# Two-layer transformer forward pass: attention branches, HGRN, cross-attention, MLP, routed experts

A Trainium2 kernel in Tile, and a series of changes to it. Each change is traced through the code, then its result is given.

The kernel takes 256 tokens of width 2048 through two layers: attention branches that are mixed and followed by an MLP, then HGRN, pooling, cross-attention and a routed-expert stage. Each large weight matmul splits its operands into F32R `hi` and `lo` parts and, except for `cmp_w1`, adds three products into a PSUM tile of the `acc` tag (for the experts' `w_down`, of the `ms` tag), while `wtile` streams the weights through `raw`, `whi` and `wlo`. SBUF tiles share slots by tag, chiefly `S4` (29 slots of 1024 floats), `S2` (10 of 512) and `tiny` (16). The scheduler generates all semaphores from the tile accesses, and a tile gets its slot at its first write, in code order within its tag. Before some DMA loads `gated` copies one column into the tile, so that the first write waits for a chosen value.

## The inputs

The reference program's inputs, by name, type and shape:

~~~text
x: float32 [1, 256, 2048]
w_in: float32 [1, 2048, 11800]
cmp_pos: float32 [1, 2, 32, 128]
cmp_w1: float32 [1, 2, 4096, 256]
cmp_w2: float32 [1, 2, 256, 128]
swa_sinks: float32 [1, 8]
w_branch: float32 [1, 3, 1024, 2048]
w_out: float32 [1, 2048, 2048]
w_mlp_in: float32 [1, 2048, 8192]
w_mlp_out: float32 [1, 8192, 2048]
norm_mix: float32 [1, 2048]
norm_mlp: float32 [1, 2048]
norm_final: float32 [2048]
rel_bias: float32 [32, 24]
mem_2: float32 [1, 256, 2048]
norm_mix_2: float32 [1, 2048]
w_in_2: float32 [1, 2048, 5120]
pool_w_2: float32 [1, 4, 256, 256]
pool_scale_2: float32 [1, 1024]
hgrn_lb_logits_2: float32 [2, 1024]
hgrn_norm_2: float32 [1, 128]
w_out_2: float32 [1, 2048, 2048]
norm_xattn_2: float32 [1, 2048]
norm_mem_2: float32 [1, 2048]
xattn_wq_2: float32 [1, 2048, 2048]
xattn_wk_2: float32 [1, 2048, 2048]
xattn_wv_2: float32 [1, 2048, 2048]
xattn_wo_2: float32 [1, 2048, 2048]
norm_ffn_2: float32 [1, 2048]
router_group_2: float32 [1, 2048, 4]
router_expert_2: float32 [1, 2048, 16]
w_gate_2: float32 [1, 16, 2048, 512]
w_up_2: float32 [1, 16, 2048, 512]
w_down_2: float32 [1, 16, 512, 2048]
norm_final_2: float32 [2048]
~~~

## The kernel

This version passes the check below. Parts that the changes do not touch are left out, as marked.

~~~python
import math
from contextlib import ExitStack
import numpy as np
import concourse.bass as bass
import concourse.tile as tile
from concourse import mybir
F32 = mybir.dt.float32
F32R = mybir.dt.float32r
I32 = mybir.dt.int32
U8 = mybir.dt.uint8
AF = mybir.ActivationFunctionType
ALU = mybir.AluOpType
AX = mybir.AxisListType
PSUM = bass.MemoryType.PSUM
DRAM = bass.MemoryType.DRAM
D = 2048
S = 256
P = 128
HD = 128
KK = 2
CB = 512
EPS = 1e-6
TINY = 1e-30
NEG = -1e30
N_LEVELS = 8
def _blocks(w, cols=None):
    w = np.asarray(w)
    k, n = w.shape
    w = w.reshape(k // (P * KK), KK, P, n // CB, CB)
    return np.ascontiguousarray(w.transpose(3, 0, 2, 1, 4))
def _col(v):
    v = np.asarray(v).reshape(-1)
    return np.ascontiguousarray(v.reshape(-1, P).T)
def _nat(x):
    return np.ascontiguousarray(np.asarray(x).reshape(2, P, -1).transpose(1, 0, 2))
def _trans(x):
    x = np.asarray(x).reshape(S, -1).T
    return np.ascontiguousarray(x.reshape(-1, P, S).transpose(1, 0, 2))
def _bucket(dist):
    n = np.maximum(dist, 0)
    ratio = np.log(np.maximum(n, 1).astype(np.float32) / np.float32(16)) / np.float32(math.log(8.0))
    large = np.minimum(16 + (ratio * np.float32(16)).astype(np.int32), 31)
    return np.where(n < 16, n, large)
# ... lines 44 to 132 left out
class Operand:
    def __init__(self, alloc, kt, name, n=S):
        self.per = 1024 // n
        self.hi = [alloc([self.per, n], F32R, name + "h") for _ in range(kt // self.per)]
        self.lo = [alloc([self.per, n], F32R, name + "l") for _ in range(kt // self.per)]
    def at(self, k, ts):
        g, j = divmod(k, self.per)
        return self.hi[g][:, j, ts], self.lo[g][:, j, ts]
    def group(self, k0, n, ts):
        g, j = divmod(k0, self.per)
        return self.hi[g][:, j:j + n, ts], self.lo[g][:, j:j + n, ts]
def tile_model(ctx, tc, A, out, dbg=None, upto=99):
    nc = tc.nc
    sb = ctx.enter_context(tc.tile_pool(name="sb", bufs=1))
    ps = ctx.enter_context(tc.tile_pool(name="ps", bufs=1, space=PSUM))
    dr = ctx.enter_context(tc.tile_pool(name="dr", bufs=1, space=DRAM))
    V, SC, G, T = nc.vector, nc.scalar, nc.gpsimd, nc.tensor
    N_RAW, N_HI, N_LO, N_S4, N_S2 = 6, 4, 4, 29, 10
    N_GATHER = 4
    def s4(shape, dt=F32, name="s4"):
        return sb.tile([P] + shape, dt, tag="S4", bufs=N_S4, name=name)
    def s2(shape, dt=F32, name="s2"):
        assert int(np.prod(shape)) <= 512
        return sb.tile([P] + shape, dt, tag="S2", bufs=N_S2, name=name)
    def s1(shape, dt=F32, name="s1"):
        assert int(np.prod(shape)) <= 256
        return sb.tile([P] + shape, dt, tag="S1", bufs=4, name=name)
    def tiny(shape, dt=F32, name="tn", bufs=16):
        assert int(np.prod(shape)) <= 8
        return sb.tile([P] + shape, dt, tag="tiny", bufs=bufs, name=name)
    def keep(shape, name, dt=F32, p=P):
        return sb.tile([p] + shape, dt, tag="k_" + name, name=name)
    def const(name, eng=None, dt=F32):
        a = A[name]
        t = sb.tile(list(a.shape), dt, tag="k_" + name, name=name)
        (eng or nc.gpsimd).dma_start(t, a)
        return t
    def acc(name="acc"):
        return ps.tile([P, CB], F32, tag="acc", bufs=4, name=name)
    def misc(name="ms", dt=F32):
        return ps.tile([P, CB], dt, tag="ms", bufs=4, name=name)
    def bc(ap, n):
        return ap.unsqueeze(len(ap.shape)).to_broadcast(list(ap.shape) + [n])
    def row_all(name, off, n):
        a = A[name]
        return bass.AP(tensor=a.tensor, offset=a.offset + off, ap=[[0, P], [1, n]])
    def dump(name, ap):
        if dbg is not None and name in dbg:
            nc.sync.dma_start(dbg[name], ap)
    def wtile(src, shape, eng=None):
        raw = sb.tile([P] + shape, F32, tag="raw", bufs=N_RAW, name="raw")
        (eng or nc.sync).dma_start(raw, src)
        hi = sb.tile([P] + shape, F32R, tag="whi", bufs=N_HI, name="whi")
        SC.copy(hi, raw)
        lo = sb.tile([P] + shape, F32R, tag="wlo", bufs=N_LO, name="wlo")
        V.tensor_sub(lo, raw, hi.bitcast(F32))
        return hi, lo
    def mm3(o, x, wh, wl, first, last):
        xh, xl = x
        T.matmul(o, xh, wh, start=first, stop=False)
        T.matmul(o, xh, wl, start=False, stop=False)
        T.matmul(o, xl, wh, start=False, stop=last)
    TS = [slice(0, P), slice(P, 2 * P)]
    def dense_block(x, kt, src):
        p = [acc(), acc()]
        for kq in range(kt // KK):
            wh, wl = wtile(src[kq], [KK, CB])
            for k in range(KK):
                kk = kq * KK + k
                for t in range(2):
                    mm3(p[t], x.at(kk, TS[t]), wh[:, k], wl[:, k], kk == 0, kk == kt - 1)
        return p
    def split(dst, src, scale=None):
        h, l = dst
        if scale is None:
            SC.copy(h, src)
            V.tensor_sub(l, src, h.bitcast(F32))
        else:
            SC.mul(h, src, scale)
            V.scalar_tensor_tensor(l, src, scale, h.bitcast(F32), op0=ALU.mult, op1=ALU.subtract)
    def transposed(nat, n=4, mk=None):
        p = (mk or misc)("tp")
        for j in range(n):
            T.transpose(p[:, j * P:(j + 1) * P], nat[:, j * P:(j + 1) * P], ident)
        return p[:, :n * P].rearrange("p (j t) -> p j t", j=n)
    def operand(kt, name):
        return Operand(s4, kt, name)
    def norm_operand(dst, k0, t, nat, gain):
        p = transposed(nat)
        y = s2([4, P], name="gx")
        V.tensor_mul(y, p, bc(gain[:, k0:k0 + 4], P))
        split(dst.group(k0, 4, TS[t]), y)
    def sumsq(ss, t, j, src):
        sq = s2([CB], name="sq")
        SC.activation(sq, src, AF.Square, accum_out=ss[:, t, j:j + 1])
    def rstd_of(ss, n, name, m=2):
        v = keep([m], "rsv" + name)
        V.tensor_reduce(v, ss, op=ALU.add, axis=AX.X)
        return rstd_from(v, n, name, m)
    def rstd_from(v, n, name, m=2):
        r = keep([m], "rsr" + name)
        q = keep([m], "rsq" + name)
        V.tensor_scalar(v, v, 1.0 / n, EPS, op0=ALU.mult, op1=ALU.add)
        G.tensor_tensor(r, v, mhalf[:, 0:1].to_broadcast([P, m]), op=ALU.pow)
        V.tensor_mul(q, r, r)
        V.tensor_mul(q, q, v)
        V.tensor_scalar(q, q, -0.5, 1.5, op0=ALU.mult, op1=ALU.add)
        V.tensor_mul(r, r, q)
        return r
    def times(r, c, name):
        y = keep([r.shape[1]], name)
        V.tensor_scalar(y, r, c, None, op0=ALU.mult)
        return y
# ... lines 246 to 250 left out
    for c in range(4):
# ... lines 252 to 255 left out
        split(h1.group(4 * c, 4, slice(0, S)), xt)
    def gated(tiles, after):
        for tl in tiles:
            flat = tl.rearrange("p a b -> p (a b)") if len(tl.shape) == 3 else tl
            V.tensor_copy(flat[:, 0:1], after)
    def load_nat(name, eng, after=None):
        ts = []
        for nb in range(4):
            x = s4([2, CB], name="xn")
            if after is not None:
                gated([x], after)
            eng.dma_start(x, A[name][:, :, nb * CB:(nb + 1) * CB])
            ts.append(x)
        return ts
    def stats(tiles, name):
        ss = keep([2, 4], "ss" + name)
        for nb in range(4):
            for t in range(2):
                sumsq(ss, t, nb, tiles[nb][:, t])
        return rstd_of(ss, D, name)
    r1 = stats(load_nat("x_nat", nc.gpsimd), "n1")
    rq = times(r1, HD ** -0.5, "rq")
    rh = times(r1, 0.5, "rh")
    relb = const("rel_bias")
    oneh, mrow, brow = [s2([CB], name="b%d" % j) for j in range(3)]
    nc.gpsimd.dma_start(oneh[:32], A["c_onehot"])
    nc.gpsimd.dma_start(mrow[:24], A["c_maskrow"])
    pb = misc("pb")
    T.matmul(pb[:24, :], relb, oneh[:32], start=True, stop=True)
    V.tensor_add(brow[:24], pb[:24, :], mrow[:24])
    bdr = dr.tile([24, CB], F32, name="bdr")
    nc.gpsimd.dma_start(bdr, brow[:24])
    def bias_tile(h0, nh=4, j0=0, n=S, after=None):
        b = s4([nh, n], name="bias")
        if after is not None:
            gated([b], after)
        src = bass.AP(tensor=bdr.tensor, offset=bdr.offset + h0 * CB + 384 - j0 - n, ap=[[1, P], [CB, nh], [1, n]])
        nc.gpsimd.dma_start(b, src)
        return b
    def backward(b, h0, nh, c, n, step=1):
        base = b[:, h0, c:c + 1]
        return bass.AP(tensor=base.tensor, offset=base.offset,
                       ap=[list(base.ap[0]), [b.shape[2], nh], [-step, n]])
    def evac_nat(p, scale, mk=None):
        y = s2([CB], name="nat")
        SC.mul(y, p, scale)
        return y
    def block_T(p, dst, j0, scale):
        for t in range(2):
            tp = transposed(evac_nat(p[t], scale[:, t:t + 1]))
            V.tensor_copy(dst[:, j0:j0 + 4, TS[t]], tp)
    def evac_block(p, scale, name):
        y = s4([2, CB], name=name)
        for t in range(2):
            SC.mul(y[:, t], p[t], scale[:, t:t + 1])
        return y
    W = A["w_in"]
    akT = s4([4, S], name="akT")
    block_T(dense_block(h1, 16, W[0]), akT, 0, r1)
    def q_blocks(w, name):
        qs = []
        for j in range(2):
            q = s4([4, S], name=name)
            block_T(dense_block(h1, 16, w[j]), q, 0, rq)
            qs.append(q)
        return qs
    aqT = q_blocks(W[1:3], "aqT")
# ... lines 323 to 344 left out
    for ty in range(2):
# ... lines 346 to 380 left out
        if ty == 0:
            for k in range(2):
                T.matmul(po[:, :30], w2[:, 0, k], zT[:, k], start=k == 0, stop=k == 1)
            V.tensor_scalar(kcm.rearrange("p a b -> p (a b)"), po[:, :30], 0.5, None, op0=ALU.mult)
        else:
            ze = s2([2, 8, 16], name="ze")
            V.memset(ze, 0.0)
            for k in range(2):
                for kv in range(2):
                    src = zT[:, k, kv * 15:(kv + 1) * 15].unsqueeze(1).to_broadcast([P, 4, 15])
                    V.tensor_copy(ze[:, k, kv * 4:(kv + 1) * 4, 0:15], src)
            for k in range(2):
                T.matmul(po[:, :P], ze[:, k].rearrange("p a b -> p (a b)"), w2[:, 1, k], start=k == 0, stop=k == 1)
            V.tensor_mul(Vz, po[:, :P].unsqueeze(1).to_broadcast([P, 8, P]), bc(hm, P))
    def probs(qT, h0, kT, bias, t, gate=None, sink=None):
        nh = 4 if t == 0 else 2
        nk = P * (t + 1)
        Ps = []
        for b in range(4 // nh):
            hl = b * nh
            hh = h0 + hl
            sp = misc("sp")
            sv = sp.rearrange("p (h k) -> p h k", h=nh)
            for j in range(nh):
                T.matmul(sv[:, j], qT[:, hl + j, TS[t]], kT[:, :nk], start=True, stop=True)
            L = s2([nh, nk], name="L")
            V.tensor_add(L, sv, backward(bias, hl, nh, nk - 1, nk))
            nm = tiny([nh], name="nm")
            V.tensor_reduce(nm, L, op=ALU.max, axis=AX.X, negate=True)
            if sink is not None:
                V.tensor_tensor(nm, nm, sink[0][:, hh:hh + nh], op=ALU.min)
            sm = tiny([nh], name="sm")
            for j in range(nh):
                SC.activation(L[:, j], L[:, j], AF.Exp, bias=nm[:, j:j + 1], accum_out=sm[:, j:j + 1])
            if sink is not None:
                e = tiny([nh], name="es")
                V.tensor_add(e, sink[1][:, hh:hh + nh], nm)
                SC.activation(e, e, AF.Exp)
                V.tensor_add(sm, sm, e)
            V.tensor_scalar(sm, sm, TINY, None, op0=ALU.max)
            V.reciprocal(sm, sm)
            if gate is not None:
                V.tensor_mul(sm, sm, gate[:, hh:hh + nh])
            V.tensor_mul(L, L, bc(sm, nk))
            Ps.append(L)
        pt = s4([t + 1, CB], name="PT")
        for kb in range(t + 1):
            tp = misc("tp")
            for j in range(4):
                T.transpose(tp[:, j * P:(j + 1) * P], Ps[j // nh][:, j % nh, kb * P:(kb + 1) * P], ident)
            SC.copy(pt[:, kb], tp)
        return pt
    def pv(o, pt, v, t, first, last):
        for kb in range(t + 1):
            T.matmul(o, v[:, kb], pt[:, kb], start=first and kb == 0, stop=last and kb == t)
    def as4(p):
        return p.rearrange("p (j t) -> p j t", j=4)
# ... lines 438 to 441 left out
    for t in range(2):
# ... lines 443 to 446 left out
        L = s2([8, 16], name="Lc")
# ... lines 448 to 467 left out
        T.transpose(tp[:, :P], L.rearrange("p a b -> p (a b)"), ident)
        V.tensor_copy(ptc[:, t], tp[:, :P])
    for kv in range(2):
        h0 = 4 * kv
        for t in range(2):
            psel = probs(aqT[kv], h0, akT[:, kv], biases[kv], t, gate=agate[:, t, 1:24:3])
            pwin = probs(aqT[kv], h0, akT[:, 2 + kv], biases[kv], t, gate=agate[:, t, 2:24:3])
            o = misc("o")
            pv(o, psel, av[:, :, kv * P:(kv + 1) * P], t, True, False)
            pv(o, pwin, av[:, :, 256 + kv * P:256 + (kv + 1) * P], t, False, False)
            for j in range(4):
                T.matmul(o[:, j * P:(j + 1) * P], Vz[:, h0 + j], ptc[:, t], start=False, stop=j == 3)
            split(bra.group(h0, 4, TS[t]), as4(o))
    if dbg and "bra" in dbg:
        dump_op(nc, dbg["bra"], bra)
    if upto <= 1:
        return
    snk = keep([8], "snk")
    nc.gpsimd.dma_start(snk, row_all("sinks", 0, 8))
    nsnk = keep([8], "nsnk")
    V.tensor_scalar(nsnk, snk, -1.0, None, op0=ALU.mult)
    def plain_branch(w, h_off, name, sink=None):
        p = dense_block(h1, 16, w[0])
        kT = s4([2, S], name=name + "kT")
        v = s4([2, S], name=name + "v")
        for t in range(2):
            y = s2([S], name="nat")
            SC.mul(y, p[t][:, :S], r1[:, t:t + 1])
            SC.mul(v[:, t], p[t][:, S:], r1[:, t:t + 1])
            V.tensor_copy(kT[:, :, TS[t]], transposed(y, 2))
        qT = q_blocks(w[1:3], name + "q")
        op = operand(8, name)
        for kv in range(2):
            bias = bias_tile(h_off + 4 * kv, after=qT[kv][:, 0, 0:1])
            for t in range(2):
                pp = probs(qT[kv], 4 * kv, kT[:, kv], bias, t, sink=sink)
                o = misc("o")
                pv(o, pp, v[:, :, kv * P:(kv + 1) * P], t, True, True)
                split(op.group(4 * kv, 4, TS[t]), as4(o))
        return op
    brb = plain_branch(W[5:8], 8, "brb", sink=(nsnk, snk))
    brc = plain_branch(W[8:11], 16, "brc")
    for n, op in (("brb", brb), ("brc", brc)):
        if dbg and n in dbg:
            dump_op(nc, dbg[n], op)
    if upto <= 2:
        return
    mixed = [s4([2, CB], name="mixed") for _ in range(4)]
    mixT = None
    for m, op in enumerate((bra, brb, brc)):
        if m == 2:
            mixT = operand(16, "mixT")
        for nb in range(4):
            pg = dense_block(h1, 16, W[11 + 4 * m + nb])
            gate = []
            for t in range(2):
                g = s2([CB], name="mg")
                SC.activation(g, pg[t], AF.Tanh, scale=rh[:, t:t + 1])
                gate.append(g)
            py = dense_block(op, 8, A["w_branch"][m, nb])
            for t in range(2):
# ... lines 529 to 542 left out
    def residual_block(nb, p, ss, h, gain):
        for t in range(2):
            V.tensor_add(x[nb][:, t], x[nb][:, t], p[t])
            finish_block(nb, t, ss, h, gain)
    def finish_block(nb, t, ss, h, gain):
        sumsq(ss, t, nb, x[nb][:, t])
        norm_operand(h, 4 * nb, t, x[nb][:, t], gain)
    def dump_x(name):
        if dbg and name in dbg:
            for nb in range(4):
                nc.sync.dma_start(dbg[name][:, :, nb * CB:(nb + 1) * CB], x[nb])
# ... lines 554 to 560 left out
    def mlp_in(c):
        hid = operand(16, "hid")
        for nb in range(4):
            p = dense_block(h2, 16, A["w_mlp_in"][4 * c + nb])
            for t in range(2):
                y = s2([CB], name="hn")
                SC.activation(y, p[t], AF.Relu, scale=r2[:, t:t + 1])
                V.tensor_mul(y, y, y)
                split(hid.group(4 * nb, 4, TS[t]), transposed(y))
        return hid
    gain3 = const("norm_mix_2")
    h3 = None
    ssa, ssb = keep([2, 4], "ssa"), keep([2, 4], "ssb")
    hids = [mlp_in(0)]
    for c in range(4):
        if c < 3:
            hids.append(mlp_in(c + 1))
        if c == 3:
            h3 = operand(16, "h3")
        for nb in range(4):
            if c == 3:
                gf = s2([CB], name="gf")
                gated([gf], hids[3].hi[nb].bitcast(F32)[:, 0, 0:1])
                nc.gpsimd.dma_start(gf, row_all("norm_final_row", nb * CB, CB))
            p = dense_block(hids[c], 16, A["w_mlp_out"][c, nb])
            for t in range(2):
                xt = x[nb][:, t]
                V.tensor_add(xt, xt, p[t])
                if c == 3:
                    sumsq(ssa, t, nb, xt)
                    V.tensor_mul(xt, xt, gf)
                    sumsq(ssb, t, nb, xt)
                    norm_operand(h3, 4 * nb, t, xt, gain3)
    ra = rstd_of(ssa, D, "na")
    vb = keep([2], "vb")
    V.tensor_reduce(vb, ssb, op=ALU.add, axis=AX.X)
    V.tensor_mul(vb, vb, ra)
    V.tensor_mul(vb, vb, ra)
    rab = rstd_from(vb, D, "nb")
    V.tensor_mul(rab, rab, ra)
    dump_x("x2")
    if upto <= 5:
        return
    W = A["w_in_2"]
    rab_h = times(rab, 0.5, "rab_h")
    one = keep([1], "one")
    V.memset(one, 1.0)
    lev = s4([8, P], F32R, name="lev")
    lev8 = s2([4, P], F32R, name="lev8")
    for dst, k0 in ((lev, 0), (lev8, 8)):
        n = dst.shape[1]
        raw = s4([n, P], name="levraw")
        gated([raw], rab[:, 0:1])
        nc.gpsimd.dma_start(raw, A["c_levels"][:, k0:k0 + n])
        SC.copy(dst, raw)
    lmask = keep([N_LEVELS, P], "lmask", U8)
    lmf = s4([N_LEVELS, P], name="lmf")
    gated([lmf], rab[:, 0:1])
    nc.gpsimd.dma_start(lmf, A["c_levelmask"])
    V.tensor_copy(lmask, lmf)
    hgn = keep([P], "hgn")
    nc.gpsimd.dma_start(hgn, row_all("hgrn_norm_2", 0, P))
    mixT2 = operand(16, "mixT2")
    def hgrn_half(hb):
        l0, d, lm = [s2([CB], name="lb%d" % j) for j in range(3)]
        gated([l0, d], rab[:, 0:1])
        nc.gpsimd.dma_start(l0, row_all("hgrn_lb", hb * CB, CB))
        nc.gpsimd.dma_start(d, row_all("hgrn_lb", 1024 + hb * CB, CB))
        V.tensor_sub(d, d, l0)
        V.scalar_tensor_tensor(l0, d, -1.0, d, op0=ALU.mult, op1=ALU.max)
        SC.activation(l0, l0, AF.Exp, scale=-1.0)
        SC.activation(l0, l0, AF.Ln, bias=one)
        V.scalar_tensor_tensor(l0, d, 0.0, l0, op0=ALU.max, op1=ALU.add)
        V.tensor_sub(lm, d, l0)
        def b2(ap):
            return ap.unsqueeze(1).to_broadcast([P, 2, CB])
        f = evac_block(dense_block(h3, 16, W[2 + hb]), rab, "f")
        a = s4([2, CB], name="a")
        b = s4([2, CB], name="b")
        V.scalar_tensor_tensor(a, f, -1.0, f, op0=ALU.mult, op1=ALU.max)
        SC.activation(a, a, AF.Exp, scale=-1.0)
        SC.activation(a, a, AF.Ln, bias=one)
        V.scalar_tensor_tensor(a, f, 0.0, a, op0=ALU.min, op1=ALU.subtract)
        V.tensor_sub(f, a, f)
        V.tensor_add(f, f, b2(lm))
        SC.activation(f, f, AF.Exp)
        V.tensor_add(a, a, b2(d))
        V.scalar_tensor_tensor(b, a, -1.0, a, op0=ALU.mult, op1=ALU.max)
        SC.activation(b, b, AF.Exp, scale=-1.0)
        SC.activation(b, b, AF.Ln, bias=one)
        V.scalar_tensor_tensor(a, a, 0.0, b, op0=ALU.max, op1=ALU.add)
        V.tensor_sub(a, a, b2(l0))
        lf = (s4([2, CB], F32R, name="lfh"), s4([2, CB], F32R, name="lfl"))
        split(lf, a)
        def silu2(p, name):
            y = s4([2, CB], name=name)
            for t in range(2):
                th = s2([CB], name="th")
                SC.activation(th, p[t], AF.Tanh, scale=rab_h[:, t:t + 1])
                SC.mul(y[:, t], p[t], rab[:, t:t + 1])
                V.scalar_tensor_tensor(y[:, t], th, 1.0, y[:, t], op0=ALU.add, op1=ALU.mult)
            return y
# ... lines 663 to 673 left out
        for h in range(4):
# ... lines 675 to 678 left out
            for t in range(2):
                E = s4([8, P], name="E")
# ... lines 681 to 694 left out
                for half in range(2):
# ... lines 696 to 700 left out
                    for j in range(4):
                        V.copy_predicated(sc[:, t], lmask[:, 4 * half + j], sp[:, j * P:(j + 1) * P])
            sp = misc("ho")
            T.matmul(sp[:, :P], E0[0][:, 0], E0[1][:, 0], start=True, stop=True)
            V.tensor_copy(sc[:, 2], sp[:, :P])
            po = misc("o")
            T.matmul(po[:, 0:P], sc[:, 0], v[:, 0, hd], start=True, stop=True)
            T.matmul(po[:, P:2 * P], sc[:, 1], v[:, 1, hd], start=True, stop=False)
# ... lines 709 to 711 left out
        for t in range(2):
# ... lines 713 to 718 left out
            V.tensor_mul(o2[t], o2[t], bc(r, P))
            split(mixT2.group(8 + 4 * hb, 4, TS[t]), transposed(o2[t].rearrange("p a b -> p (a b)")), 0.5)
    for hb in range(2):
        hgrn_half(hb)
    u = [evac_block(dense_block(h3, 16, W[8 + j]), rab, "u") for j in range(2)]
    pws = keep([8], "pws")
    nc.gpsimd.dma_start(pws, A["pool_scale_2"])
    for g in range(4):
        band = s2([2, S], name="band")
        pw = s2([2, S], name="pw")
        gated([band, pw], u[g // 2][:, 0, 0:1])
        nc.gpsimd.dma_start(band, A["c_band"][:, :, g])
        nc.gpsimd.dma_start(pw, A["pool_w"][:, g])
        pp = misc("pp")
        for c in range(2):
            cc = 2 * (g % 2) + c
            for s in range(2):
                T.matmul(pp[:, c * S:(c + 1) * S], u[g // 2][:, s, cc * P:(cc + 1) * P], band[:, s],
                         start=s == 0, stop=s == 1)
        pT = s2([2, S], name="pT")
        V.tensor_copy(pT.rearrange("p a b -> p (a b)"), pp)
        po = misc("po")
        for dd in range(2):
            for c in range(2):
                T.matmul(po[:, dd * S:(dd + 1) * S], pw[:, c, dd * P:(dd + 1) * P], pT[:, c], start=c == 0, stop=c == 1)
        for dd in range(2):
            k = 2 * g + dd
            h, l = mixT2.at(k, slice(0, S))
            split((h, l), po[:, dd * S:(dd + 1) * S], pws[:, k:k + 1])
    if dbg and "mixT2" in dbg:
        dump_op(nc, dbg["mixT2"], mixT2)
    if upto <= 6:
        return
# ... lines 752 to 778 left out
    for j in range(4):
# ... lines 780 to 791 left out
        L = s2([2, S], name="xL")
        for t in range(2):
            SC.activation(L[:, t], sv[:, t], AF.Exp, bias=nm[:, t:t + 1], accum_out=sm[:, t:t + 1])
        V.reciprocal(sm, sm)
        V.tensor_mul(L, L, bc(sm, S))
        tp = misc("tp")
        for mb in range(2):
            for t in range(2):
                T.transpose(tp[:, mb * S + t * P:mb * S + (t + 1) * P], L[:, t, mb * P:(mb + 1) * P], ident)
        pT = s2([2, S], name="xPT")
        V.tensor_copy(pT.rearrange("p a b -> p (a b)"), tp)
        for b in range(2):
            po = misc("xo")
            for dd in range(2):
                d0 = (2 * b + dd) * P
                for mb in range(2):
                    T.matmul(po[:, dd * S:(dd + 1) * S], v[:, mb, d0:d0 + P], pT[:, mb], start=mb == 0, stop=mb == 1)
            split(oT.group(4 * j + 2 * b, 2, slice(0, S)), po.rearrange("p (a b) -> p a b", a=2))
    gain6 = const("norm_ffn_col")
    wr = s2([16, 20], name="wr")
    gated([wr], oT.hi[0].bitcast(F32)[:, 0, 0:1])
    nc.gpsimd.dma_start(wr, A["router"])
    ss6 = keep([2, 4], "ss6")
    hn = []
    prt = [misc("prt%d" % t) for t in range(2)]
    for nb in range(4):
        p = dense_block(oT, 16, A["xwo"][nb])
        gr = s2([CB], name="gr")
        gated([gr], oT.hi[nb].bitcast(F32)[:, 0, 0:1])
        nc.gpsimd.dma_start(gr, row_all("norm_ffn_2_row", nb * CB, CB))
        hn.append((s4([2, CB], F32R, name="hnh"), s4([2, CB], F32R, name="hnl")))
        for t in range(2):
            xt = x[nb][:, t]
            V.tensor_add(xt, xt, p[t])
            sumsq(ss6, t, nb, xt)
            y = s2([4, P], name="gx")
            V.tensor_mul(y, transposed(xt), bc(gain6[:, 4 * nb:4 * nb + 4], P))
            yn = s2([CB], name="gn")
            V.tensor_mul(yn, xt, gr)
            split((hn[nb][0][:, t], hn[nb][1][:, t]), yn)
            for j in range(4):
                k = 4 * nb + j
                T.matmul(prt[t][:, :20], y[:, j], wr[:, k], start=k == 0, stop=k == 15)
    r6 = rstd_of(ss6, D, "n6")
    dump_x("x4")
    if upto <= 8:
        return
    def small(shape, name):
        return keep(shape, "rt_" + name)
    down4 = const("c_down4")
    before = const("c_before")
    iota = const("c_iota")
    ones = keep([P], "ones")
    V.memset(ones, 1.0)
    dn = down4.unsqueeze(1).to_broadcast([P, 2, 4])
    def first_max(z, name):
        m = small([2], name + "m")
        V.tensor_reduce(m, z, op=ALU.max, axis=AX.X)
        o = small([2, 4], name + "o")
        V.tensor_tensor(o, z, bc(m, 4), op=ALU.is_equal)
        V.tensor_mul(o, o, dn)
        f = small([2], name + "f")
        V.tensor_reduce(f, o, op=ALU.max, axis=AX.X)
        V.tensor_tensor(o, o, bc(f, 4), op=ALU.is_equal)
        return m, o
    lg = small([2, 20], "lg")
    for t in range(2):
        V.tensor_scalar(lg[:, t], prt[t][:, :20], r6[:, t:t + 1], None, op0=ALU.mult)
    gm4, gs4 = small([2], "gm"), small([2], "gs")
    pg = small([2, 4], "pg")
# ... lines 862 to 880 left out
    V.tensor_mul(w1, w1, ptop)
    r6h, r62 = times(r6, 0.5, "r6h"), small([2], "r62")
    V.tensor_mul(r62, r6, r6h)
    V.tensor_mul(w1, w1, r62)
    V.tensor_mul(e2, e2, w1)
# ... lines 886 to 889 left out
    V.tensor_copy(comb[:, :, 4], r6h)
    pr = misc("pr")
    T.matmul(pr[:, 0:4], before, oh[:, 0], start=True, stop=True)
    T.matmul(pr[:, 4:8], before, oh[:, 1], start=True, stop=False)
    T.matmul(pr[:, 4:8], ones, oh[:, 0], start=False, stop=True)
    T.matmul(pr[:, 8:12], ones, oh[:, 0], start=True, stop=False)
    T.matmul(pr[:, 8:12], ones, oh[:, 1], start=False, stop=True)
    rk4, rank = small([2, 4], "rk4"), small([2], "rank")
    V.tensor_mul(rk4, pr[:, 0:8].rearrange("p (t g) -> p t g", t=2), oh)
    V.tensor_reduce(rank, rk4, op=ALU.add, axis=AX.X)
    def gather(slot0, members):
        n = len(members)
        N = n * P
        sel = [(s2 if n <= 4 else s4)([n, P], F32R, name="Pm") for _ in range(2)]
        for t in range(2):
            for m, member in enumerate(members):
                V.tensor_scalar(sel[t][:, m], iota[:, slot0:slot0 + P], rank[:, t:t + 1], member[:, t],
                                op0=ALU.is_equal, op1=ALU.mult)
        per = 1024 // N
        hi = [s4([per, N], F32R, name="hgh") for _ in range(16 // per)]
        lo = [s4([per, N], F32R, name="hgl") for _ in range(16 // per)]
        kb = CB // N
        for k0 in range(0, 16, kb):
            for part, op in ((0, hi), (1, lo)):
                pg = acc("pg")
                for j in range(kb):
                    b, c = divmod(k0 + j, 4)
                    for t in range(2):
                        T.matmul(pg[:, j * N:(j + 1) * N], hn[b][part][:, t, c * P:(c + 1) * P],
                                 sel[t].rearrange("p a b -> p (a b)"), start=t == 0, stop=t == 1)
                dst = op[k0 // per][:, k0 % per:k0 % per + kb].rearrange("p a b -> p (a b)")
                if part == 0:
                    SC.copy(dst, pg)
                else:
                    V.tensor_copy(dst, pg)
        got = []
        for m in range(n):
            tp = acc("tp")
            for t in range(2):
                T.transpose(tp[:, TS[t]], sel[t][:, m].bitcast(F32), ident)
            back = s1([2, P], F32R, name="back")
            V.tensor_copy(back.rearrange("p a b -> p (a b)"), tp[:, :S])
            pc = acc("pc")
            for t in range(2):
                T.matmul(pc[:, :5], sel[t][:, m].bitcast(F32), comb[:, t], start=t == 0, stop=t == 1)
            cs = tiny([5], name="cs")
            V.tensor_copy(cs, pc[:, :5])
            ms = slice(m * P, (m + 1) * P)
            got.append((lambda k, ms=ms: (hi[k // per][:, k % per, ms], lo[k // per][:, k % per, ms]), cs, back))
        return got
    def experts(hg, cs, back, weights, last=False):
        ya = [misc("ya") for _ in range(4)]
        for e in range(4):
            wg, wu, wd, eng = weights(e)
            pp = []
            for w in (wg, wu):
                p = acc("gu")
                for kq in range(8):
                    wh, wl = wtile(w[kq], [KK, CB], eng)
                    for k in range(KK):
                        kk = kq * KK + k
                        mm3(p, hg(kk), wh[:, k], wl[:, k], kk == 0, kk == 15)
                pp.append(p)
            sg, hid = s2([CB], name="sg"), s2([CB], name="hid")
            SC.activation(sg, pp[0], AF.Tanh, scale=cs[:, 4:5])
            V.scalar_tensor_tensor(hid, sg, 1.0, pp[0], op0=ALU.add, op1=ALU.mult)
            V.scalar_tensor_tensor(hid, hid, cs[:, e:e + 1], pp[1], op0=ALU.mult, op1=ALU.mult)
            hh, hl = s2([4, P], F32R, name="hh"), s2([4, P], F32R, name="hl")
            split((hh, hl), transposed(hid, 4, acc))
            for nb in range(4):
                for kq in range(2):
                    wh, wl = wtile(wd[nb, kq], [KK, CB], eng)
                    for k in range(KK):
                        kk = kq * KK + k
                        mm3(ya[nb], (hh[:, kk], hl[:, kk]), wh[:, k], wl[:, k],
                            e == 0 and kk == 0, e == 3 and kk == 3)
        for nb in range(4):
            yh, yl = s2([CB], F32R, name="yh"), s2([CB], F32R, name="yl")
            split((yh, yl), ya[nb])
            for t in range(2):
                po = acc("un")
                T.matmul(po, back[:, t], yh, start=True, stop=False)
                T.matmul(po, back[:, t], yl, start=False, stop=True)
                V.tensor_add(x[nb][:, t], x[nb][:, t], po)
    def static(g):
        return lambda e: (A["w_gate"][4 * g + e], A["w_up"][4 * g + e], A["w_down"][4 * g + e], nc.sync)
    for g0 in range(0, 4, N_GATHER):
        got = gather(0, [oh[:, :, g:g + 1] for g in range(g0, g0 + N_GATHER)])
        for g in range(g0, g0 + N_GATHER):
            experts(*got[g - g0], static(g))
    late = got[-1][1][:, 0:1]
    over, osum = small([4], "over"), small([2], "osum")
    V.tensor_scalar(over, pr[:, 8:12], 128.0, None, op0=ALU.is_gt)
    V.tensor_reduce(osum[:, 0:1], over, op=ALU.add, axis=AX.X)
    gi = small([4], "gi")
    V.tensor_scalar(gi, down4, -1.0, 4.0, op0=ALU.mult, op1=ALU.add)
    V.tensor_mul(gi, gi, over)
    V.tensor_reduce(osum[:, 1:2], gi, op=ALU.add, axis=AX.X)
    oint = keep([2], "rt_oint", I32)
    V.tensor_copy(oint, osum)
    mem4, member = small([2, 4], "mem4"), small([2, 1], "member")
    V.tensor_mul(mem4, oh, over.unsqueeze(1).to_broadcast([P, 2, 4]))
    V.tensor_reduce(member[:, :, 0], mem4, op=ALU.add, axis=AX.X)
    any_over = nc.values_load(oint[0:1, 0:1], min_val=0, max_val=1)
    which = nc.values_load(oint[0:1, 1:2], engines=(mybir.EngineType.Activation,), min_val=0, max_val=3)
    with tc.If(any_over > 0):
        def dyn(name, e):
            w = A[name][bass.ds(which * 4 + e, 1)]
            return w.rearrange("a b c p k n -> (a b) c p k n") if len(w.shape) == 6 else w.rearrange(
                "a b p k n -> (a b) p k n")
        got = gather(P, [member])
        experts(*got[0], lambda e: (dyn("w_gate", e), dyn("w_up", e), dyn("w_down", e), nc.scalar))
    dump_x("x5")
    ss7 = keep([2, 4], "ss7")
    for nb in range(4):
        for t in range(2):
            sumsq(ss7, t, nb, x[nb][:, t])
    r7 = rstd_of(ss7, D, "n7")
    for nb in range(4):
        gr = s2([CB], name="gr")
        gated([gr], late)
        nc.gpsimd.dma_start(gr, row_all("norm_final_2_row", nb * CB, CB))
        for t in range(2):
            xt = x[nb][:, t]
            V.scalar_tensor_tensor(xt, xt, r7[:, t:t + 1], gr, op0=ALU.mult, op1=ALU.mult)
            nc.sync.dma_start(out[TS[t], nb * CB:(nb + 1) * CB], xt)
def dump_op(nc, dst, op):
    n = len(op.hi)
    for g in range(n):
        nc.sync.dma_start(dst[0, :, g * op.per:(g + 1) * op.per], op.hi[g].bitcast(F32))
        nc.sync.dma_start(dst[1, :, g * op.per:(g + 1) * op.per], op.lo[g].bitcast(F32))
def _launch(inputs, build):
    import concourse.bacc as _bacc
    import concourse.tile as _tile
    from concourse.bass_utils import run_bass_kernel_spmd as _run
    arrays = {f"in_{k}": v for k, v in _prepare(inputs).items()}
    nc = _bacc.Bacc("TRN2", target_bir_lowering=False, num_devices=1)
    A = {k[3:]: nc.dram_tensor(k, v.shape, mybir.dt.from_np(v.dtype), kind="ExternalInput").ap()
         for k, v in arrays.items()}
    out = nc.dram_tensor("out", (S, D), F32, kind="ExternalOutput").ap()
# ... lines 1030 to 1033 left out
def kernel(**inputs):
    return _launch(inputs, tile_model)
~~~

## The check

Each version is built for the chip and then run in the instruction-level simulator with its race detector on. The run must end, and the outputs must be finite and agree with the reference within bounds. A version can fail by a data race (a PSUM bank conflict among them), a semaphore race, a deadlock, NaN or inf, wrong values, a read of memory that it has not written, or a refusal by the build. The simulator fills memory that was never written with NaN and refuses most reads of bytes that still belong to an earlier tile. Tile gives a tile its slot at its first write; tiles of one tag take their slots in the order in which the code first writes them, while other ready work may be reordered; a deadlock over slots is found when the kernel is built.

## Change 1, to the kernel above

~~~diff
--- before.py
+++ after.py
@@ -498,7 +498,7 @@
         qT = q_blocks(w[1:3], name + "q")
         op = operand(8, name)
         for kv in range(2):
-            bias = bias_tile(h_off + 4 * kv, after=qT[kv][:, 0, 0:1])
+            bias = bias_tile(h_off + 4 * kv)
             for t in range(2):
                 pp = probs(qT[kv], 4 * kv, kT[:, kv], bias, t, sink=sink)
                 o = misc("o")
@@ -580,7 +580,6 @@
         for nb in range(4):
             if c == 3:
                 gf = s2([CB], name="gf")
-                gated([gf], hids[3].hi[nb].bitcast(F32)[:, 0, 0:1])
                 nc.gpsimd.dma_start(gf, row_all("norm_final_row", nb * CB, CB))
             p = dense_block(hids[c], 16, A["w_mlp_out"][c, nb])
             for t in range(2):
~~~

The change drops the early one-column writes that held back the loads of the `bias` tile in `plain_branch` and of `gf` in the last `mlp_out` pass, so each DMA becomes its tile's first write. Two things are to be checked: whether the `bias` DMA gets its `S4` slot without waiting on work queued behind it, and whether the `gf` DMA does the same for its `S2` slot.

`bias_tile` fills its tile with one DMA: `src` covers P rows of 4 × 256, all of `[nh, n]`. In the write order of `S4` each `bias` follows `v`, `kT` and both `q` tiles and precedes its own `PT` tiles. The fullest call is the one for `brc`: `h1` holds 8, `bra` 4, `brb` 4, then `kT`, `v`, one `q`, one `bias`, one `PT` and four `op` tiles, 25 of 29. What a `bias` may wait for is an older attention tile, such as a `q`, `bias` or `PT`. `probs`, `pv` and `split` free those on Tensor, Scalar and Vector and issue nothing on GpSimd. A DMA without a slot is not ready, so ready GpSimd work may pass it.

In pass `c == 3` the `S2` order per `nb` is `gf`, then `sq`, `sq`, `gx` for each `t`. The `gf` DMA writes all 512 columns. Ahead of it stand the `hn` tiles of `mlp_in(3)`, freed by Vector squares and Tensor transposes. `sq` has no reader, and `split` frees `gx`. One `gf` and one temporary are enough, against ten slots. The following GpSimd `pow`, in `rstd_of(ssa, D, "na")`, frees nothing that `gf` needs.

Verdict: it passes the check.

Result: the version passed the check.

## Change 2, to the kernel above

~~~diff
--- before.py
+++ after.py
@@ -826,9 +826,6 @@
             sumsq(ss6, t, nb, xt)
             y = s2([4, P], name="gx")
             V.tensor_mul(y, transposed(xt), bc(gain6[:, 4 * nb:4 * nb + 4], P))
-            yn = s2([CB], name="gn")
-            V.tensor_mul(yn, xt, gr)
-            split((hn[nb][0][:, t], hn[nb][1][:, t]), yn)
             for j in range(4):
                 k = 4 * nb + j
                 T.matmul(prt[t][:, :20], y[:, j], wr[:, k], start=k == 0, stop=k == 15)
@@ -836,6 +833,19 @@
     dump_x("x4")
     if upto <= 8:
         return
+    hn = []
+    for nb in range(4):
+        gr = s2([CB], name="gr")
+        nc.gpsimd.dma_start(gr, row_all("norm_ffn_2_row", nb * CB, CB))
+        y = s4([2, CB], name="hn")
+        hi = s4([2, CB], F32R, name="hnh")
+        for t in range(2):
+            V.scalar_tensor_tensor(y[:, t], x[nb][:, t], r6[:, t:t + 1], gr, op0=ALU.mult, op1=ALU.mult)
+        lo = s4([2, CB], F32R, name="hnl")
+        if dbg and "h" in dbg:
+            nc.sync.dma_start(dbg["h"][:, :, nb * CB:(nb + 1) * CB], y)
+        split((hi, lo), y)
+        hn.append((hi, lo))
     def small(shape, name):
         return keep(shape, "rt_" + name)
     down4 = const("c_down4")
~~~

The change moves the making of `hn` from the router loop to after `r6`, and now multiplies `x` by `r6` as well as by `gr` before the split. Two things are to be checked: whether the `S4` and `S2` slots suffice with the earlier `hnh`, `hnl` and `gr` tiles still declared, and whether the factors `r6h` and `r62` in `comb` suit the `hn` they are applied to.

The router loop still appends `hnh` and `hnl` tiles, but no line writes those eight any more, and a slot is given at the first write, so they take none. The loop's `gr` is loaded without a reader and is freed when its DMA ends. In the new loop `y` is freed by `split`. At the first `gather`, `x` holds 4 `S4` slots, the new `hn` 8, `hi` 8 and `lo` 8, which makes 28 of 29. The four new `gr` tiles fit in ten `S2` slots. The slots hold.

`r6h` is 0.5·`r6`, and `r62` is `r6`·`r6h`, or 0.5·`r6`². Column 4 of `comb` is `r6h`, and it reaches `experts` as `cs[:, 4:5]`, the scale of `AF.Tanh`. The weight `cs[:, e:e + 1]` carries `r62`. These factors suit `hn = x * gr`, for which the gate and up sums g and u lack `r6`: 0.5·`r6`²·g·u·(1 + tanh(0.5·`r6`·g)) is SiLU(`r6`·g) times `r6`·u.

`hn` now holds `r6 * x * gr`, so g and u each contain `r6` already. The tanh sees 0.5·`r6`²·g, and the product carries `r6`⁴. That is right where `r6` is 1, at a mean square of about 1; elsewhere `experts` adds wrong sums into `x`, and the output is wrong.

Verdict: it gives wrong values.

Result: the version gave wrong values.

~~~text
output 0 (1, 256, 2048): relative error 1.178e+00 (under 2e-2 is asked for); farthest at (0, 199, 248): 21.38890838623047 for -24.105361938476562
~~~

## Change 3, to the kernel above

~~~diff
--- before.py
+++ after.py
@@ -623,7 +623,6 @@
     mixT2 = operand(16, "mixT2")
     def hgrn_half(hb):
         l0, d, lm = [s2([CB], name="lb%d" % j) for j in range(3)]
-        gated([l0, d], rab[:, 0:1])
         nc.gpsimd.dma_start(l0, row_all("hgrn_lb", hb * CB, CB))
         nc.gpsimd.dma_start(d, row_all("hgrn_lb", 1024 + hb * CB, CB))
         V.tensor_sub(d, d, l0)
@@ -725,9 +724,8 @@
     nc.gpsimd.dma_start(pws, A["pool_scale_2"])
     for g in range(4):
         band = s2([2, S], name="band")
+        nc.gpsimd.dma_start(band, A["c_band"][:, :, g])
         pw = s2([2, S], name="pw")
-        gated([band, pw], u[g // 2][:, 0, 0:1])
-        nc.gpsimd.dma_start(band, A["c_band"][:, :, g])
         nc.gpsimd.dma_start(pw, A["pool_w"][:, g])
         pp = misc("pp")
         for c in range(2):
~~~

The change removes the `gated` writes before the loads of `l0` and `d` in `hgrn_half` and of `band` and `pw` in the pooling loop. Two things are to be checked: whether the `l0` and `d` DMAs obtain `S2` slots without blocking Pool work that those slots' release needs, and whether `band` and `pw` are wholly written before the matmuls read them and take their slots in a satisfiable order.

In the `S2` write order `lev8` stands ahead of the first half's `l0`, and its `SC.copy(dst, raw)` reads a `raw` still gated on `rab[:, 0:1]`. So `l0` and `d` take slots after the `pow` for `rab` and after the level loads. They follow `gf`, `sq` and `gx` of the last MLP pass, which Scalar and Vector work frees; `lev8`, `l0`, `d` and `lm` make four of ten. In the second half, a DMA that has no slot is not ready. The `pow` of `rstd_from` writes a `keep` tile and needs no `S2` slot, so it can go ahead.

Each `band` and `pw` DMA fills its whole `[2, S]` tile, and the matmuls into `pp` and `po` depend on those writes. Issuing the `band` DMA above `pw = s2(...)` alters no order, because the `tile()` call takes no slot. Per `g` the order is `band`, `pw`, `pT`. The next `band` follows `pT`, whose copy needs the current `band` consumed. A `band` that lands early waits for `u`, but `evac_block` and `dense_block` take no `S2` slot, so three of ten slots serve a trip.

Verdict: it passes the check.

Result: the version passed the check.

## Change 4, to the kernel above

~~~diff
--- before.py
+++ after.py
@@ -147,13 +147,16 @@
     ps = ctx.enter_context(tc.tile_pool(name="ps", bufs=1, space=PSUM))
     dr = ctx.enter_context(tc.tile_pool(name="dr", bufs=1, space=DRAM))
     V, SC, G, T = nc.vector, nc.scalar, nc.gpsimd, nc.tensor
-    N_RAW, N_HI, N_LO, N_S4, N_S2 = 6, 4, 4, 29, 10
+    N_RAW, N_HI, N_LO, N_S4, N_S2 = 6, 4, 4, 25, 6
+    N_L = 6
     N_GATHER = 4
     def s4(shape, dt=F32, name="s4"):
         return sb.tile([P] + shape, dt, tag="S4", bufs=N_S4, name=name)
     def s2(shape, dt=F32, name="s2"):
         assert int(np.prod(shape)) <= 512
         return sb.tile([P] + shape, dt, tag="S2", bufs=N_S2, name=name)
+    def own(tag, bufs, shape, dt=F32):
+        return sb.tile([P] + shape, dt, tag=tag, bufs=bufs, name=tag)
     def s1(shape, dt=F32, name="s1"):
         assert int(np.prod(shape)) <= 256
         return sb.tile([P] + shape, dt, tag="S1", bufs=4, name=name)
@@ -297,7 +300,7 @@
         return bass.AP(tensor=base.tensor, offset=base.offset,
                        ap=[list(base.ap[0]), [b.shape[2], nh], [-step, n]])
     def evac_nat(p, scale, mk=None):
-        y = s2([CB], name="nat")
+        y = own("nat", 3, [CB])
         SC.mul(y, p, scale)
         return y
     def block_T(p, dst, j0, scale):
@@ -403,7 +406,7 @@
             sv = sp.rearrange("p (h k) -> p h k", h=nh)
             for j in range(nh):
                 T.matmul(sv[:, j], qT[:, hl + j, TS[t]], kT[:, :nk], start=True, stop=True)
-            L = s2([nh, nk], name="L")
+            L = own("L", N_L, [nh, nk])
             V.tensor_add(L, sv, backward(bias, hl, nh, nk - 1, nk))
             nm = tiny([nh], name="nm")
             V.tensor_reduce(nm, L, op=ALU.max, axis=AX.X, negate=True)
@@ -491,7 +494,7 @@
         kT = s4([2, S], name=name + "kT")
         v = s4([2, S], name=name + "v")
         for t in range(2):
-            y = s2([S], name="nat")
+            y = own("nat", 3, [CB])[:, :S]
             SC.mul(y, p[t][:, :S], r1[:, t:t + 1])
             SC.mul(v[:, t], p[t][:, S:], r1[:, t:t + 1])
             V.tensor_copy(kT[:, :, TS[t]], transposed(y, 2))
@@ -813,6 +816,7 @@
     nc.gpsimd.dma_start(wr, A["router"])
     ss6 = keep([2, 4], "ss6")
     hn = []
+    hdr = dr.tile([P, 4, 2, CB], F32, name="hdr")
     prt = [misc("prt%d" % t) for t in range(2)]
     for nb in range(4):
         p = dense_block(oT, 16, A["xwo"][nb])
~~~

The change sets `N_S4` to 25 and `N_S2` to 6, moves `L` and `nat` to tags of their own, and declares `hdr` in DRAM. Two things are to be checked: whether `hn`, kept for the `gather` inside the `If`, fits in `S4` beside `x` and the first `gather`'s `hi` and `lo`, and whether the separate `L` and `nat` tags have enough slots for `probs` and `block_T`.

`hn` is eight `S4` tiles, and `x` is four. Both outlive the first `gather`: `experts` adds into `x`, and `gather(P, [member])` in the `If` reads `hn` again. With `n` = 4, `N` is 512 and `per` is 2, so `hi` and `lo` have eight tiles each. Every group's `experts` reads `hg(kk)` for `kk` 0 to 15. That is 28 tiles needed together, against 25 slots.

Twelve are taken, which leaves 13. First writes alternate `hi[0]`, `lo[0]`, `hi[1]` and so on; at `k0` = 12 `hi[6]` takes the last slot, and `V.tensor_copy(dst, pg)` into `lo[6]` gets none. The `pg` tiles for `lo` at 12 and 13 and for `hi` and `lo` at 14 then hold all four `acc` slots, so Tensor stops at `k0` = 15. `experts`, whose `acc` tiles come later, cannot start, and its weights fill `whi` and `raw`. The 25 holders are freed by `experts`, by the later `gather` and, for `x`, by the output loop, and all of these wait behind `lo[6]`. The circle is closed.

`probs` makes one `L` for `t` = 0 and two for `t` = 1, within six slots. Each `nat` is freed by its transposes, within three. Neither tag is part of the circle.

Verdict: it deadlocks.

Result: the version deadlocked.

~~~text
DeadlockException: Deadlock detected!
Tile whi_18301 (needed by I-18302, InstTensorCopy from kernel.py::189) is waiting for a slot of tag 'whi' (without tag= or offset=, a tile's tag is its name) of pool 'sb' (bufs=4); all of that tag's slots are held by whi_18253, whi_18265, whi_18277, whi_18289.
Tile raw_18372 (needed by I-18373, InstDMACopy from kernel.py::187) is waiting for a slot of tag 'raw' (without tag= or offset=, a tile's tag is its name) of pool 'sb' (bufs=6); all of that tag's slots are held by raw_18299, raw_18311, raw_18323, raw_18335, raw_18348, raw_18360.
[cut]
~~~

## Change 5, to the kernel above

This one passes the check and is taken as given; a later change starts from it.

~~~diff
--- before.py
+++ after.py
@@ -147,13 +147,16 @@
     ps = ctx.enter_context(tc.tile_pool(name="ps", bufs=1, space=PSUM))
     dr = ctx.enter_context(tc.tile_pool(name="dr", bufs=1, space=DRAM))
     V, SC, G, T = nc.vector, nc.scalar, nc.gpsimd, nc.tensor
-    N_RAW, N_HI, N_LO, N_S4, N_S2 = 6, 4, 4, 29, 10
+    N_RAW, N_HI, N_LO, N_S4, N_S2 = 6, 4, 4, 26, 6
+    N_L = 6
     N_GATHER = 4
     def s4(shape, dt=F32, name="s4"):
         return sb.tile([P] + shape, dt, tag="S4", bufs=N_S4, name=name)
     def s2(shape, dt=F32, name="s2"):
         assert int(np.prod(shape)) <= 512
         return sb.tile([P] + shape, dt, tag="S2", bufs=N_S2, name=name)
+    def own(tag, bufs, shape, dt=F32):
+        return sb.tile([P] + shape, dt, tag=tag, bufs=bufs, name=tag)
     def s1(shape, dt=F32, name="s1"):
         assert int(np.prod(shape)) <= 256
         return sb.tile([P] + shape, dt, tag="S1", bufs=4, name=name)
@@ -170,7 +173,9 @@
     def acc(name="acc"):
         return ps.tile([P, CB], F32, tag="acc", bufs=4, name=name)
     def misc(name="ms", dt=F32):
-        return ps.tile([P, CB], dt, tag="ms", bufs=4, name=name)
+        return ps.tile([P, CB], dt, tag="ms", bufs=3, name=name)
+    def turn(name="tr"):
+        return ps.tile([P, CB], F32, tag="tr", bufs=1, name=name)
     def bc(ap, n):
         return ap.unsqueeze(len(ap.shape)).to_broadcast(list(ap.shape) + [n])
     def row_all(name, off, n):
@@ -211,7 +216,7 @@
             SC.mul(h, src, scale)
             V.scalar_tensor_tensor(l, src, scale, h.bitcast(F32), op0=ALU.mult, op1=ALU.subtract)
     def transposed(nat, n=4, mk=None):
-        p = (mk or misc)("tp")
+        p = (mk or turn)("tp")
         for j in range(n):
             T.transpose(p[:, j * P:(j + 1) * P], nat[:, j * P:(j + 1) * P], ident)
         return p[:, :n * P].rearrange("p (j t) -> p j t", j=n)
@@ -297,7 +302,7 @@
         return bass.AP(tensor=base.tensor, offset=base.offset,
                        ap=[list(base.ap[0]), [b.shape[2], nh], [-step, n]])
     def evac_nat(p, scale, mk=None):
-        y = s2([CB], name="nat")
+        y = own("nat", 3, [CB])
         SC.mul(y, p, scale)
         return y
     def block_T(p, dst, j0, scale):
@@ -403,7 +408,7 @@
             sv = sp.rearrange("p (h k) -> p h k", h=nh)
             for j in range(nh):
                 T.matmul(sv[:, j], qT[:, hl + j, TS[t]], kT[:, :nk], start=True, stop=True)
-            L = s2([nh, nk], name="L")
+            L = own("L", N_L, [nh, nk])
             V.tensor_add(L, sv, backward(bias, hl, nh, nk - 1, nk))
             nm = tiny([nh], name="nm")
             V.tensor_reduce(nm, L, op=ALU.max, axis=AX.X, negate=True)
@@ -491,7 +496,7 @@
         kT = s4([2, S], name=name + "kT")
         v = s4([2, S], name=name + "v")
         for t in range(2):
-            y = s2([S], name="nat")
+            y = own("nat", 3, [CB])[:, :S]
             SC.mul(y, p[t][:, :S], r1[:, t:t + 1])
             SC.mul(v[:, t], p[t][:, S:], r1[:, t:t + 1])
             V.tensor_copy(kT[:, :, TS[t]], transposed(y, 2))
@@ -813,6 +818,7 @@
     nc.gpsimd.dma_start(wr, A["router"])
     ss6 = keep([2, 4], "ss6")
     hn = []
+    hdr = dr.tile([P, 4, 2, CB], F32, name="hdr")
     prt = [misc("prt%d" % t) for t in range(2)]
     for nb in range(4):
         p = dense_block(oT, 16, A["xwo"][nb])
@@ -820,18 +826,19 @@
         gated([gr], oT.hi[nb].bitcast(F32)[:, 0, 0:1])
         nc.gpsimd.dma_start(gr, row_all("norm_ffn_2_row", nb * CB, CB))
         hn.append((s4([2, CB], F32R, name="hnh"), s4([2, CB], F32R, name="hnl")))
+        yn = s4([2, CB], name="yn")
         for t in range(2):
             xt = x[nb][:, t]
             V.tensor_add(xt, xt, p[t])
             sumsq(ss6, t, nb, xt)
             y = s2([4, P], name="gx")
             V.tensor_mul(y, transposed(xt), bc(gain6[:, 4 * nb:4 * nb + 4], P))
-            yn = s2([CB], name="gn")
-            V.tensor_mul(yn, xt, gr)
-            split((hn[nb][0][:, t], hn[nb][1][:, t]), yn)
+            V.tensor_mul(yn[:, t], xt, gr)
+            split((hn[nb][0][:, t], hn[nb][1][:, t]), yn[:, t])
             for j in range(4):
                 k = 4 * nb + j
                 T.matmul(prt[t][:, :20], y[:, j], wr[:, k], start=k == 0, stop=k == 15)
+        nc.gpsimd.dma_start(hdr[:, nb], yn)
     r6 = rstd_of(ss6, D, "n6")
     dump_x("x4")
     if upto <= 8:
@@ -897,7 +904,7 @@
     rk4, rank = small([2, 4], "rk4"), small([2], "rank")
     V.tensor_mul(rk4, pr[:, 0:8].rearrange("p (t g) -> p t g", t=2), oh)
     V.tensor_reduce(rank, rk4, op=ALU.add, axis=AX.X)
-    def gather(slot0, members):
+    def gather(slot0, members, hn):
         n = len(members)
         N = n * P
         sel = [(s2 if n <= 4 else s4)([n, P], F32R, name="Pm") for _ in range(2)]
@@ -938,7 +945,7 @@
             got.append((lambda k, ms=ms: (hi[k // per][:, k % per, ms], lo[k // per][:, k % per, ms]), cs, back))
         return got
     def experts(hg, cs, back, weights, last=False):
-        ya = [misc("ya") for _ in range(4)]
+        ya = [misc("ya") for _ in range(3)] + [turn("ya")]
         for e in range(4):
             wg, wu, wd, eng = weights(e)
             pp = []
@@ -974,7 +981,7 @@
     def static(g):
         return lambda e: (A["w_gate"][4 * g + e], A["w_up"][4 * g + e], A["w_down"][4 * g + e], nc.sync)
     for g0 in range(0, 4, N_GATHER):
-        got = gather(0, [oh[:, :, g:g + 1] for g in range(g0, g0 + N_GATHER)])
+        got = gather(0, [oh[:, :, g:g + 1] for g in range(g0, g0 + N_GATHER)], hn)
         for g in range(g0, g0 + N_GATHER):
             experts(*got[g - g0], static(g))
     late = got[-1][1][:, 0:1]
@@ -997,7 +1004,13 @@
             w = A[name][bass.ds(which * 4 + e, 1)]
             return w.rearrange("a b c p k n -> (a b) c p k n") if len(w.shape) == 6 else w.rearrange(
                 "a b p k n -> (a b) p k n")
-        got = gather(P, [member])
+        hr = []
+        for nb in range(4):
+            yn = s4([2, CB], name="yn")
+            nc.gpsimd.dma_start(yn, hdr[:, nb])
+            hr.append((s4([2, CB], F32R, name="hnh"), s4([2, CB], F32R, name="hnl")))
+            split(hr[nb], yn)
+        got = gather(P, [member], hr)
         experts(*got[0], lambda e: (dyn("w_gate", e), dyn("w_up", e), dyn("w_down", e), nc.scalar))
     dump_x("x5")
     ss7 = keep([2, 4], "ss7")
~~~

## Change 6, on top of change 5

~~~diff
--- before.py
+++ after.py
@@ -496,14 +496,14 @@
         kT = s4([2, S], name=name + "kT")
         v = s4([2, S], name=name + "v")
         for t in range(2):
-            y = own("nat", 3, [CB])[:, :S]
+            y = s2([S], name="nat")
             SC.mul(y, p[t][:, :S], r1[:, t:t + 1])
             SC.mul(v[:, t], p[t][:, S:], r1[:, t:t + 1])
             V.tensor_copy(kT[:, :, TS[t]], transposed(y, 2))
         qT = q_blocks(w[1:3], name + "q")
         op = operand(8, name)
         for kv in range(2):
-            bias = bias_tile(h_off + 4 * kv, after=qT[kv][:, 0, 0:1])
+            bias = bias_tile(h_off + 4 * kv)
             for t in range(2):
                 pp = probs(qT[kv], 4 * kv, kT[:, kv], bias, t, sink=sink)
                 o = misc("o")
@@ -585,7 +585,6 @@
         for nb in range(4):
             if c == 3:
                 gf = s2([CB], name="gf")
-                gated([gf], hids[3].hi[nb].bitcast(F32)[:, 0, 0:1])
                 nc.gpsimd.dma_start(gf, row_all("norm_final_row", nb * CB, CB))
             p = dense_block(hids[c], 16, A["w_mlp_out"][c, nb])
             for t in range(2):
~~~

The change returns `plain_branch`'s `nat` tile to the `S2` tag and drops the gating writes before the `bias` and `gf` loads. Two things are to be checked: whether six `S2` slots, taken in code order, cover `nat` and `gf` beside the other tiles of the tag, and whether the ungated `bias` DMA gets one of 26 `S4` slots without holding up work that must free it.

In `plain_branch` the tile `y = s2([S], name="nat")` is made twice per call. Each is written by `SC.mul` and freed by the two transposes of `transposed(y, 2)`. The call takes no other `S2` tile, since `q_blocks` and `probs` draw `nat` and `L` from tags of their own, so two of six slots serve it. In pass `c == 3` the order per `nb` is `gf`, then `sq`, `sq`, `gx` for each `t`. `sq` has no reader, `split` frees `gx`, and `V.tensor_mul(xt, xt, gf)` frees `gf`. One `gf` and one temporary are enough, and the `hn` tiles ahead are freed by Vector and Tensor.

`bias` still follows `v`, `kT` and both `q` tiles in the order of `S4`, and its DMA fills the whole tile. The peak comes in the `brc` call at `kv` = 1, `t` = 1: `h1` 8, `bra` 4, `brb` 4, `kT`, `v`, one `q`, `bias`, `PT` and four `op` tiles, 25 of 26. When the second `bias` is due, `op.hi[0]` and `op.lo[0]` already have slots. The remaining `kv` = 0 work therefore needs no further `S4` slot, uses no GpSimd compute, and frees its `q`, `bias` and `PT`.

Verdict: it passes the check.

Result: the version passed the check.

## Change 7, to the kernel above

~~~diff
--- before.py
+++ after.py
@@ -1007,7 +1007,7 @@
     r7 = rstd_of(ss7, D, "n7")
     for nb in range(4):
         gr = s2([CB], name="gr")
-        gated([gr], late)
+        gated([gr], got[0][1][:, 0:1])
         nc.gpsimd.dma_start(gr, row_all("norm_final_2_row", nb * CB, CB))
         for t in range(2):
             xt = x[nb][:, t]
~~~

The change makes the write that gates each final `gr` load read column 0 of `got[0][1]` in place of `late`. Two things are to be checked: whether the `cs` tile that `got[0][1]` names at that point has been written on every path through `tc.If(any_over > 0)`, and whether its `tiny` slot still belongs to it when the four copies read it.

`late` is taken from `got` before the `If`, so it names a `cs` tile of the first `gather`, which is always written. Inside the `If`, `got = gather(P, [member])` rebinds the Python name. The body is traced whatever the runtime value, so after it `got[0][1]` is the `cs` of the conditional `gather`. Its only write, `V.tensor_copy(cs, pc[:, :5])`, lies in the body. The body runs only when one of the four groups has more than 128 of the 256 tokens. With every count at or below 128, `over` is zero, `any_over` is 0, and nothing writes that `cs`.

Its slot is one of the 16 of tag `tiny`, which the `nm`, `sm` and `es` tiles of `probs` used earlier. No later `tiny` tile takes the slot back, but on the skipped path its bytes still belong to such an earlier tile. The first `gated([gr], got[0][1][:, 0:1])` reads column 0 there, and the simulator refuses the read.

The copied value itself would not reach the output: the `gr` DMA overwrites the copied column before `V.scalar_tensor_tensor` reads it.

Verdict: it reads memory that it has not written, or goes out of bounds.

Result: the version read memory that it had not written, or went out of bounds.

~~~text
RuntimeError: Attempt to read data for sbuf tensor cs_23452 (id: 4305) accessed memory that's potentially conflicting with
  - nm_3008 (line 162, 
~~~
